# A change to a kernel

A Trainium2 kernel in raw Bass. Each change is traced through the code before it is run; then its result is given, and at the end why.

## The inputs

From the reference program:

~~~python
D_MODEL = 1024
BATCH = 1
SEQ = 512
DEPTH = 2
GRID_W = 64
CTX_LEN = 256
D_MIX = D_MODEL
D_FOURIER = D_MIX // 2
FOURIER_GROUPS = 8
FOURIER_GW = D_FOURIER // FOURIER_GROUPS
D_MLSTM = D_MIX - D_FOURIER
MLSTM_HEADS = 4
MLSTM_HD = D_MLSTM // MLSTM_HEADS
N_GATE = 4 * MLSTM_HEADS
D_IN = D_FOURIER + 2 * D_MLSTM + N_GATE
CONV_K = 3
CHUNK = 128
D_FF = 2816
N_MOD = 9
FFN_RES = 0.5
EPS = 1e-6
kernel_name = "hybrid_fourier_mlstm_macaron_dit"
_drawn_inputs = setup_inputs
def setup_inputs(seed: int = 0) -> dict:
    key = jax.random.key(seed)
    ks = jax.random.split(key, 20)
    nrm = lambda k, shape, s: jax.random.normal(k, shape, jnp.float32) * s
    forget_bias = jnp.linspace(3.0, 6.0, MLSTM_HEADS, dtype=jnp.float32)
    gb = nrm(ks[14], (DEPTH, 4, MLSTM_HEADS), 0.1)
    gb = gb + jnp.stack([jnp.zeros_like(forget_bias), forget_bias,
                         jnp.zeros_like(forget_bias), forget_bias])[None]
    return {
        "x": nrm(ks[0], (BATCH, SEQ, D_MODEL), 1.0),
        "c": nrm(ks[1], (BATCH, D_MODEL), 1.0),
        "ctx": nrm(ks[2], (BATCH, CTX_LEN, D_MODEL), 1.0),
        "c_ctx": nrm(ks[3], (D_MODEL,), 1.0),
        "w_ada": nrm(ks[4], (DEPTH, D_MODEL, N_MOD * D_MODEL), 0.5 * D_MODEL ** -0.5),
        "b_ada": nrm(ks[5], (DEPTH, N_MOD * D_MODEL), 0.02),
        "norm_w": 1.0 + nrm(ks[6], (DEPTH, 6, D_MODEL), 0.05),
        "w_ff_in": nrm(ks[7], (DEPTH, 2, D_MODEL, 2 * D_FF), D_MODEL ** -0.5),
        "w_ff_out": nrm(ks[8], (DEPTH, 2, D_FF, D_MODEL), D_FF ** -0.5),
        "w_in": nrm(ks[9], (DEPTH, D_MODEL, D_IN), D_MODEL ** -0.5),
        "w_fmix": nrm(ks[10], (DEPTH, FOURIER_GROUPS, FOURIER_GW, FOURIER_GW), FOURIER_GW ** -0.5),
        "conv_w": nrm(ks[11], (DEPTH, CONV_K, CONV_K, D_MLSTM), (CONV_K * CONV_K) ** -0.5),
        "conv_b": nrm(ks[12], (DEPTH, D_MLSTM), 0.02),
        "w_qkv": nrm(ks[13], (DEPTH, 3, MLSTM_HEADS, MLSTM_HD, MLSTM_HD), MLSTM_HD ** -0.5),
        "gate_b": gb,
        "mlstm_norm_w": 1.0 + nrm(ks[15], (DEPTH, D_MLSTM), 0.05),
        "w_out": nrm(ks[16], (DEPTH, D_MIX, D_MODEL), D_MIX ** -0.5),
    }
def setup_inputs(seed=0):
    import zlib
    import numpy as np
    out = dict(_drawn_inputs(seed))
    spreads = {}
    factors = {'conv_b': 3.072, 'mlstm_norm_w': 4.469}
    for name, (base, spread) in spreads.items():
        noise = np.random.default_rng([zlib.crc32(name.encode()), seed]).standard_normal(out[name].shape)
        drawn = base * np.exp(spread * noise) if base else spread * noise
        out[name] = __import__('jax').numpy.asarray(drawn.astype(out[name].dtype))
    for name, factor in factors.items():
        out[name] = (out[name] * factor).astype(out[name].dtype)
    return out
~~~

## The kernel

This version passes the check below. Parts that the changes do not touch are left out, as marked.

~~~python
from contextlib import ExitStack, contextmanager
import numpy as np
import concourse.bass as bass
from concourse import mybir
F32 = mybir.dt.float32
F32R = mybir.dt.float32r
BF16 = mybir.dt.bfloat16
ALU = mybir.AluOpType
ACT = mybir.ActivationFunctionType
AX_X = mybir.AxisListType.X
P = 128
D = 1024
# ... lines 13 to 18 left out
FC = D_FF // P
# ... lines 20 to 22 left out
SLOT = 2048
# ... lines 24 to 26 left out
START = 1
# ... lines 28 to 46 left out
LEAD = 4
ST = FC - LEAD
def plan():
    subs = []
    units = iter([(n, n // 4 + 4, n % 4) for n in range(4 * (DEPTH * HALVES - 4))])
    slot = hj = y = done = proj = mix = gate = fast = 0
    xn = NT
    for l in range(DEPTH):
        for j in range(3):
            kind = "mix" if j == 1 else "ffn"
# ... lines 57 to 59 left out
            k_slots = 4 if kind == "mix" else FC // 2
            s = dict(l=l, j=j, kind=kind, final=final, groups=groups, k_slots=k_slots, slot=slot, hj=hj, y=y, y_done=done,
                     xn=xn, proj=proj, mix=mix, gate=gate,
                     next=None if final else ((l, j + 1) if j < 2 else (l + 1, 0)))
            s["in_slots"] = 7 if kind == "mix" else FC + LEAD
            s["in_groups"] = [NTL // 2, NTL // 2] if final else [GT, GT]
            s["late"] = s["in_groups"][1]
            s["fast"] = kind == "ffn" and not final
            s["st"] = fast
            s["wide"] = s["in_groups"][0] * P
            s["units_in"] = [[next(units) for _ in range(n)] for n in UNITS_IN.get((l, j), [])]
            s["units_out"] = [{slot_: next(units) for slot_ in of} for of in UNITS_OUT.get((l, j), ((), ()))]
            subs.append(s)
            slot += s["in_slots"] + len(groups) * k_slots
            hj += 2 * len(groups) * k_slots
            y += sum(groups)
            done += sum(groups) - len(groups)
            xn += 0 if final else sum(groups)
            gate += 1
            if kind == "mix":
                mix += 1
            else:
                proj += FC + LEAD
                fast += 0 if final else 1
    return subs
SUBS = plan()
class Count:
    def __init__(self, eng, sem):
        self.eng, self.sem, self.n, self.term = eng, sem, 0, 0
    def mark(self, ins):
        ins.then_inc(self.sem, 1)
        self.n += 1
    def wait(self):
        self.eng.wait_ge(self.sem, self.n + self.term)
    def link(self, ins):
        self.mark(ins)
        self.wait()
    def wait_back(self, back):
        self.eng.wait_ge(self.sem, self.n - back + self.term)
    @contextmanager
    def loop(self, trips, per):
        base = self.n
        with self.eng.Fori(0, trips) as i:
            self.term = i * per
            yield i
        assert self.n - base == per, (self.n - base, per)
        self.term = 0
        self.n = base + trips * per
def scan_k(d, t):
    return (t + 2) % NT if d == 0 else NT - 1 - t
def scan_t(d, k):
# ... lines 111 to 116 stand in the diff
def head_tiles(sub):
    n = sum(sub["groups"])
    return [list(range(min(GT, n))), list(range(GT, n))]
def streams(half):
    return 1 if half >= (DEPTH - 1) * HALVES + 10 else 2
def build(nc, x_in, w_ada0, w_ada_t, c_row_in, w_ff_in, w_ff_out, w_in, w_gates, w_out, w_qkv, cvec_in, gate_b_in,
          b_col_in, nw_col_in, nw_out_in, convw_in, convb_in, hn_w_in, fmix_in, dft_l_in, dft_c_in, dft_g_in, tri_in, x_out, gate_out_rows, nm_store, out):
    ctx = ExitStack()
    with ctx:
        def sb(name, shape, dt=F32):
            return ctx.enter_context(nc.sbuf_tensor(name, shape, dt))
        inner = ExitStack()
        t13 = inner.enter_context(nc.sbuf_tensor("t13", [P, 2, 2, KC // 2, GW], F32R))
        inner.close()
        x = sb("x", [P, NT, D])
        inner = ExitStack()
        xn_hi = inner.enter_context(nc.sbuf_tensor("xn_hi", [P, KC, TOK], F32R))
        xn_lo = inner.enter_context(nc.sbuf_tensor("xn_lo", [P, KC, TOK], F32R))
        inner.close()
        arena = sb("arena", [P, XN + 2 * HG])
        hj_all = sb("hj_all", [P, 2, 4, GW], F32R)
        hj_hi, hj_lo = ([hj_all[:, a, i, :] for i in range(4)] for a in range(2))
        raw = [sb(f"raw{i}", [P, SLOT]) for i in range(2)]
        inner = ExitStack()
        w_sum = inner.enter_context(nc.sbuf_tensor("w_sum", [P, 2, 2, SLOT], F32))
        inner.close()
        w_all = sb("w_all", [P, 2, 2, SLOT], F32R)
        w_hi, w_lo = ([w_all[:, i, a, :] for i in range(2)] for a in range(2))
        acc = sb("acc", [P, 2, HB])
        junk = sb("junk", [P, D], BF16)
        silu_row = sb("silu_row", [P, 2, D])
        ada_col = sb("ada_col", [P, 4, 2])
        gate_row = sb("gate_row", [P, 2, D])
        ident = sb("ident", [P, P])
        ones = sb("ones", [P, 8])
        cvec = sb("cvec", [P, KC, 2])
        silu_c = sb("silu_c", [P, KC, 2])
        b_col = sb("b_col", [P, DEPTH * HALVES * 4])
        nw_col = sb("nw_col", [P, DEPTH, 3, KC])
        nw_out = sb("nw_out", [P, DEPTH, 3, KC])
        vecs = sb("vecs", [P, HALVES, 4, 2])
        m_scale, m_shift = silu_c, cvec
        stat = sb("stat", [P, 6, 8])
        convw = sb("convw", [P, DEPTH, HEADS, 9])
        convb = sb("convb", [P, DEPTH, HEADS])
        hn_w = sb("hn_w", [P, DEPTH, HEADS])
        gate_b = sb("gate_b", [P, DEPTH, 16])
        eps = ones[:, 1:2]
        ps = ctx.enter_context(nc.psum_tensor("ps", [P, 8, 512], F32))
        def at(off, n):
# ... lines 167 to 170 left out
        def gate_weight(par):
            both = w_hi[par][:, 0:KC * 32].rearrange("p (k a j) -> p k a j", k=KC, a=2)
            return both[:, :, 0], both[:, :, 1], raw[par][:, 0:KC * 16].rearrange("p (k j) -> p k j", k=KC)
        def hidden(sub, g, c):
            w = sub["groups"][g] * P
            src = hid_w if sub["final"] else hid[:, g]
            return src[:, c, 0:w] if isinstance(c, int) else src[:, bass.ds(c, 1), 0:w].rearrange("p a w -> p (a w)")
# ... lines 178 to 236 left out
        def gate_out(sub, f, part):
            b, col, _, wd = part
            if sub["final"]:
                src = hid_w[:, bass.ds(f, 1), col:col + wd] if not isinstance(f, int) else hid_w[:, f:f + 1, col:col + wd]
            else:
                src = hid[:, b // 2, bass.ds(f, 1), 0:wd] if not isinstance(f, int) else hid[:, b // 2, f:f + 1, 0:wd]
# ... lines 243 to 254 left out
        def small(n, which="gate", end=A_DFTG):
# ... lines 256 to 295 left out
        S = {}
        for name in (
            "c_in silu_one row_spread first_part x_late mod_made mod_act early_consts consts pool_consts ada0_used x_in "
            "w_raw0 w_raw1 w_hi w_lo w_used "
# ... lines 300 to 307 left out
        ).split():
# ... lines 309 to 311 left out
        N_SLOTS = SUBS[-1]["slot"] + SUBS[-1]["in_slots"] + SUBS[-1]["k_slots"]
# ... lines 313 to 322 left out
        def out_steps(sub, g, loop, per):
            k = sub["k_slots"]
# ... lines 325 to 342 left out
        def norm_work(sub, g, s):
# ... lines 344 to 346 left out
            if sub["kind"] == "ffn" and g == 0 and not sub["final"]:
                t = t // 2 if t % 2 == 0 else -1
                c = lo = c // 2 if c % 2 == 0 else -1
            if sub["kind"] == "mix" and g == 0:
# ... lines 351 to 354 left out
        def norm_stages(sub, g):
            if sub["kind"] == "ffn" and g == 0 and not sub["final"]:
                return 2 * sub["groups"][g] + 2
            if sub["kind"] == "mix" and g == 0:
# ... lines 359 to 366 left out
        def mixer_act(act, sub, split_w, first_out, late_split, load_constants, gate_store):
            m, n0 = sub["mix"], sub["slot"]
# ... lines 369 to 371 left out
            def evac(ch):
                n = n0 + ch // 2 + (1 if ch >= 4 else 0)
                act.wait_ge(S["w_used"], 2 * n + ch % 2 + 1 + START)
# ... lines 375 to 384 left out
            def split(s):
# ... lines 386 to 399 left out
            split(2)
            evac(2)
            evac(3)
            split(3)
            conv_silu(0)
            split(4)
# ... lines 406 to 412 left out
            split(5)
# ... lines 414 to 416 left out
            split(6)
# ... lines 418 to 425 left out
            split(7)
# ... lines 427 to 441 left out
            split(8)
# ... lines 443 to 507 left out
        def mixer_dve(dve, own, sub, split_w, first_out, gate_cols):
            m, n0, l = sub["mix"], sub["slot"], sub["l"]
# ... lines 510 to 514 left out
            def split(s):
# ... lines 516 to 535 left out
            def gates_copy():
                dve.wait_ge(S["w_used"], 2 * (n0 + 3) + START)
# ... lines 538 to 591 left out
            split(2)
            conv(0)
            split(3)
# ... lines 595 to 597 left out
            split(4)
# ... lines 599 to 601 left out
            split(5)
            gates_max()
            gates_m()
            split(6)
# ... lines 606 to 608 left out
            split(7)
# ... lines 610 to 680 left out
            dve.wait_ge(S["w_used"], 2 * (n0 + 7) + START)
            link(nc.vector.memset(vtok[:, :, HD:HV], 1.0))
            link(nc.vector.memset(cst[:, :, 0, :], 0.0))
            split(8)
# ... lines 685 to 703 left out
        def head_out(pe, sub, h, b):
            mh = 4 * sub["mix"] + h
# ... lines 706 to 711 left out
        def mixer_pe(pe, sub, turn_late, banks_free, gate_rows):
            mm = nc.tensor.matmul
            m, n0 = sub["mix"], sub["slot"]
# ... lines 715 to 717 left out
            def chunk(ch, groups):
                n = n0 + ch // 2 + (1 if ch >= 4 else 0)
                pe.wait_ge(S["w_lo"], n + 1 + START)
                if ch >= 4:
                    pe.wait_ge(S["win_evac"], 12 * m + ch - 2)
                hi = w_hi[n % 2][:].rearrange("p (k n) -> p k n", k=KC)
                lo = w_lo[n % 2][:].rearrange("p (k n) -> p k n", k=KC)
# ... lines 725 to 751 left out
            pe.wait_ge(S["w_lo"], n + 1 + START)
            both = w_hi[n % 2][:, 0:KC * 32].rearrange("p (k j) -> p k j", k=KC)
# ... lines 754 to 794 left out
            def project(h, a):
# ... lines 796 to 798 left out
                elif a == 2:
# ... lines 800 to 893 left out
        def _(sp):
            loop = plain_loop(sp)
            def load(n, par, src, width=SLOT, split=None):
                if not isinstance(n, int) or n >= 2:
                    sp.wait_ge(S["w_lo"], n - 1 + START)
                dst = raw[par][:, 0:width] if split is None else raw[par][:].rearrange("p (c n) -> p c n", c=split)
                sp.dma_start(dst, src).then_inc(S[f"w_raw{par}"], 16)
            def unit(count, half, u):
                l, h = divmod(half, HALVES)
                sp.wait_ge(S["ada_used"], 2 * count + START)
                src = w_ada_t[l].rearrange("(h u) p k -> u p h k", u=4)[u, :, h, :]
                sp.dma_start(acc[:].rearrange("p a n -> p (a n)"), src).then_inc(S["ada_raw"], 16)
            def first_half(i):
                src = w_ada0.rearrange("(k p) n -> p k n", p=P)[:, :, i * HB:(i + 1) * HB]
                sp.dma_start(ada0(i), src).then_inc(S["ada_first"][i], 16)
            def last_columns():
                src = w_ada0.rearrange("(k p) n -> p k n", p=P)[:, :, 3 * HB + 2 * P:4 * HB]
                sp.dma_start(ada0_part(), src).then_inc(S["ada_first"][2], 16)
            def first_units(i, units):
                for u in units:
                    sp.dma_start(ada0_t(i)[:, u, :], w_ada_t[0, 4 * i + u]).then_inc(S["ada0_raw"][4 * (i - 2) + u], 16)
            def load_x(tiles, name):
                for t in tiles:
                    sp.dma_start(x[:, t, :], x_in[t]).then_inc(S[name], 16)
            def maxima_store(sub):
                m = sub["mix"]
                sp.wait_ge(S["g_rows"], m + 1)
                for d in range(2):
                    for t in range(NT):
                        p0 = d * 32 + 4 * scan_k(d, t)
                        sp.dma_start(nm_store[:, d, t, :], m_row[p0:p0 + 4]).then_inc(S["nm_st"], 16)
            def maxima_load(sub, h):
                k, n_out = 4 * sub["mix"] + h, sum(sub["groups"])
                if h == 0:
                    sp.wait_ge(S["nm_st"], 16 * 2 * NT * (sub["mix"] + 1))
                    sp.wait_ge(S["w_used"], 2 * (sub["slot"] + 7) + START)
                    sp.wait_ge(S["dft_in"], 32 * (sub["mix"] + 1))
                elif h > 1:
                    sp.wait_ge(S["io_mm"], 2 * (k - 1))
                sp.dma_start(wt(h)[:, :, 0:n_out, :], nm_store[h:h + 1, :, 0:n_out, :].to_broadcast([P, 2, n_out, P])).then_inc(S[f"nm_in{h % 2}"], 16)
            sp.dma_start(cvec[:], cvec_in).then_inc(S["c_in"], 16)
            first_half(0)
            for dst, src in ((b_col[:], b_col_in), (nw_col[:], nw_col_in)):
                sp.dma_start(dst, src).then_inc(S["early_consts"], 16)
            first_units(2, (0, 1))
            first_half(1)
            first_units(2, (2,))
            load_x(range(GT), "x_in")
            first_units(2, (3,))
            first_units(3, range(2))
            last_columns()
            load(0, 0, w_ff_in[0, 0, 0])
            load_x(range(GT, NT), "x_late")
            load(1, 1, w_ff_in[0, 0, 1])
            for dst, src in ((nw_out[:], nw_out_in), (convw[:], convw_in), (convb[:], convb_in), (hn_w[:], hn_w_in), (gate_b[:], gate_b_in)):
                sp.dma_start(dst, src).then_inc(S["consts"], 16)
            for sub in SUBS:
                l, j, n0 = sub["l"], sub["j"], sub["slot"]
                par0 = n0 % 2
                if sub["kind"] == "ffn":
                    for k in range(LEAD):
                        if n0 + k > 1:
                            load(n0 + k, (par0 + k) % 2, w_ff_in[l, j // 2, k])
                    w = w_ff_out[l, j // 2].rearrange("(s c p) n -> s p c n", c=2, p=P)
                    ahead = range(LEAD, FC + LEAD)
                    load(n0 + LEAD, (par0 + LEAD) % 2, w_ff_in[l, j // 2, 0])
                    for k in ahead:
                        if k + 1 in ahead:
                            load(n0 + k + 1, (par0 + k + 1) % 2, w_ff_in[l, j // 2, k + 1 - LEAD])
                        if k == LEAD and sub["fast"] and sub["st"]:
                            sp.wait_ge(S["xs"], sub["xn"])
                            for t in range(NT):
                                sp.dma_start(x_out[t], x[:, t, :]).then_inc(S["xs_out"], 16)
                        if k == FC + LEAD - 1:
                            load(n0 + sub["in_slots"], (par0 + sub["in_slots"]) % 2, w[0], split=2)
                        if sub["fast"] and k >= 2 * LEAD:
                            for what in sub["units_in"][k - 2 * LEAD]:
                                unit(*what)
                else:
                    src = w_in[l].rearrange("(k p) n -> p k n", p=P)
                    for s in range(7):
                        if s == 2:
                            load(n0 + 2, par0, w_gates[l], KC * 16)
                        else:
                            c0 = (D // 2, 3 * D // 4, 0, 0, D // 4, D, 5 * D // 4)[s]
                            load(n0 + s, (par0 + s) % 2, src[:, :, c0:c0 + 256], split=KC)
                    w = w_out[l].rearrange("(s c p) n -> s p c n", c=2, p=P)
                for g in range(len(sub["groups"])):
# ... lines 982 to 989 stand in the diff
                                sp.wait_ge(S["xs_out"], 16 * NT * sub["st"])
                            for t in range(NT):
                                sp.dma_start(x[:, t, :], (x_out if sub["st"] else x_in)[t]).then_inc(S["x_back"], 16)
                        if sub["kind"] == "mix" and g == 0 and s == 1:
                            maxima_store(sub)
                            maxima_load(sub, 0)
                            maxima_load(sub, 1)
                        if sub["kind"] == "mix" and g == 0 and s == 2:
                            maxima_load(sub, 2)
                            maxima_load(sub, 3)
                        if held is not None:
                            unit(*held)
                        held = what
            for p_ in range(NTL):
                sp.wait_ge(S["x_new"], SUBS[-1]["y"] + p_ + 1)
                sp.dma_start(out[p_], x[:, p_, :]).then_inc(S["out_dma"], 16)
            sp.wait_ge(S["out_dma"], 16 * NTL)
        @block.gpsimd
        def _(pool):
            nc.gpsimd.memset(ones[:, 0:1], 1.0)
            nc.gpsimd.memset(eps, EPS)
            nc.gpsimd.memset(ident[:], 0.0).then_inc(S["pool_consts"], 1)
            pool.wait_ge(S["pool_consts"], 1)
            nc.gpsimd.affine_select(out=ident[:], in_=ident[:], compare_op=ALU.not_equal, fill=1.0, base=0,
                                    pattern=[[-1, P]], channel_multiplier=1).then_inc(S["pool_consts"], 1)
            steps = Count(pool, S["fold"])
            def fold(sub, h):
                fold_tmp = junk[:].bitcast(F32)
                lat, low = mixT[:, 1, h, :], mixT[:, 0, h, :]
                w0 = sub["groups"][0] * P
                q, n = NTL * P // 4, NTL * P // 2
                def at_tok(i, count, back=False):
                    src, j = (low, i) if i < w0 else (lat, i - w0)
                    return src[:, j:j - count if j >= count else None:-1] if back else src[:, j:j + count]
                up, down = at_tok(1, q - 1), at_tok(n - 1, q - 1, True)
                up2, down2 = at_tok(n + 1, q - 1), at_tok(2 * n - 1, q - 1, True)
                t_ = [fold_tmp[:, i * q:i * q + q - 1] for i in range(4)]
                spare = [fold_tmp[:, i * q + q - 1:i * q + q] for i in range(2)]
                pool.wait_ge(S["win_evac"], 12 * sub["mix"] + 4 + h + 1)
                if steps.n:
                    steps.wait()
                nc.gpsimd.tensor_tensor(t_[0], up, down2, ALU.add)
                nc.gpsimd.tensor_tensor(t_[1], down, up2, ALU.add)
                nc.gpsimd.tensor_tensor(t_[2], up, down2, ALU.subtract)
                nc.gpsimd.tensor_tensor(t_[3], down, up2, ALU.subtract)
                for i in range(2):
                    ins = nc.gpsimd.tensor_tensor(spare[i], at_tok(i * q, 1), at_tok(n + i * q, 1), ALU.add)
                steps.mark(ins)
                steps.wait()
                for i in range(2):
# ... lines 1040 to 1057 left out
                pool.sem_inc(S["folded"], 1)
            def select(sub, h):
                n_out = sum(sub["groups"])
                pool.wait_ge(S[f"nm_in{h % 2}"], 16 * (HEADS // 2 * sub["mix"] + h // 2 + 1))
                if h:
                    pool.wait_ge(S["cst_sb"], 2 * (HEADS * sub["mix"] + h) - 1)
# ... lines 1064 to 1073 left out
            def sums(sub, q, par, first=False, second=False):
                n, tq = q + (sub["slot"] + 2 * LEAD), q + ST * sub["st"]
                a11, a12, a21, a22 = (raw[par][:, i * HB:(i + 1) * HB] for i in range(4))
                s21 = s_sum(sub["slot"] % 2, first)
                pool.wait_ge(S[f"w_raw{par}"], n * 8 + (16 - 8 * par))
                if second:
                    pool.wait_ge(S["w_used"], 2 * (sub["slot"] + 2 * LEAD) + START)
                elif not first:
# ... lines 1082 to 1089 left out
            pool.wait_ge(S["w_hi"], 1)
            pool.wait_ge(S["w_lo"], START)
            nc.gpsimd.tensor_tensor(w_lo[0][:, 0:SLOT], raw[0][:], w_hi[0][:, 0:SLOT].bitcast(F32), ALU.subtract).then_inc(S["w_lo"], 1)
            pool.wait_ge(S["x_in"], 16 * GT)
            pool.wait_ge(S["x_late"], 16 * (NT - GT))
            for sub in SUBS:
                if sub["kind"] == "ffn":
# ... lines 1097 to 1103 left out
                if sub["kind"] == "mix":
# ... lines 1105 to 1109 left out
        def _(act):
            loop = plain_loop(act)
            def split_w(n, par, narrow=False):
                if isinstance(n, int) and n >= N_SLOTS:
                    return
                act.wait_ge(S[f"w_raw{par}"], n * 8 + (16 - 8 * par))
                if not isinstance(n, int) or n >= 2:
                    act.wait_ge(S["w_used"], n * 2 - 2 + START)
                dst, src = gate_weight(par)[::2] if narrow else (w_hi[par], raw[par][:])
                nc.scalar.activation(dst, src, ACT.Copy).then_inc(S["w_hi"], 1)
            def hj(sub, g, c, hs, b):
                if g == 0:
                    if sub["kind"] == "ffn":
                        act.wait_ge(S["h_done"], sub["proj"] + sub["in_slots"] if sub["final"] else c + (sub["proj"] + LEAD + 1))
                    elif c < HEADS:
                        act.wait_ge(S["f_sb"], HEADS * sub["mix"] + c + 1)
                    else:
                        act.wait_ge(S["mix_done"], HEADS * sub["mix"] + c - HEADS + 1)
                act.wait_ge(S["w_used"], hs - 3 + START)
                w = sub["groups"][g] * P
                nc.scalar.activation(split_h(sub, b)[0][:, 0:w], hidden(sub, g, c), ACT.Copy).then_inc(S["hj_hi"], 1)
            def stage(sub, g, s):
                tiles, y0, x0 = tiles_of(sub)[g], sub["y"] + g * sub["groups"][0], sub["xn"] + g * sub["groups"][0]
                a, b, _, c, _ = norm_work(sub, g, s)
                if sub["kind"] == "mix":
# ... lines 1135 to 1166 left out
            def square_y(sub, g, i):
                n_end = sub["slot"] + sub["in_slots"] + (g + 1) * sub["k_slots"]
                if i < sub["groups"][g] - 1:
                    act.wait_ge(S["y_done"], sub["y_done"] + g * (sub["groups"][0] - 1) + i + 1)
                else:
                    act.wait_ge(S["w_used"], 2 * n_end + START)
# ... lines 1173 to 1193 left out
            def load_constants(sub):
                l, j = sub["l"], sub["j"]
                if sub["kind"] == "mix":
# ... lines 1197 to 1215 left out
            def first_out(sub):
                nb = sub["slot"] + sub["in_slots"]
                for c in range(2):
                    hj(sub, 0, c, 2 * nb + c, nb % 2 * 2 + c)
# ... lines 1220 to 1244 left out
            act.sem_inc(S["modded"], 1)
# ... lines 1246 to 1251 left out
            def gate_silu(sub, k, n, f, s, groups):
                act.wait_ge(S["w_used"], n * 2 + 2 + START)
# ... lines 1254 to 1293 left out
            def pair_hi(sub, i, r, first=False):
                par0 = sub["slot"] % 2
                ins = nc.scalar.activation(pair_out(par0, i, 0), pair_raw(par0, i, raw[r], first), ACT.Copy)
                ins.then_inc(S["w_hi" if i == 3 else "q_hi"], 1)
            def copy_out(sub, i, bank_):
                nc.scalar.activation(fast_tmp(sub, i), ps[:, bank_, 0:sub["wide"]], ACT.Copy).then_inc(S["snap"], 1)
            def fast_in(sub):
                n0, st = sub["slot"], ST * sub["st"]
                par0, n1 = n0 % 2, n0 + 2 * LEAD
                for k, n, f, s in tail_steps(sub):
                    if k < 2 * LEAD - 1:
                        split_w(n + 1, (par0 + s + 1) % 2)
                    else:
                        act.wait_ge(S[f"w_raw{par0}"], n1 * 8 + (16 - 8 * par0))
                        act.wait_ge(S["w_used"], 2 * (n1 - 1) + START)
# ... lines 1309 to 1319 left out
                act.wait_ge(S["w_used"], 2 * n1 + START)
# ... lines 1321 to 1323 left out
                t_hi(sub, 4, 6)
                for q, s in fast_steps(sub, loop, 0):
                    tq, n = q + st, q + n1
                    a, d, b = fast_banks(s)
                    r = (par0 + s + 1) % 2
                    last = isinstance(q, int) and q == ST - 1
                    act.wait_ge(S["prod"], tq * 6 + 1)
                    copy_out(sub, 2 * s, a)
                    if not last:
                        act.wait_ge(S[f"w_raw{r}"], (n + 1) * 8 + (16 - 8 * r))
                        act.wait_ge(S["prod"], tq * 6 + 2)
                        pair_hi(sub, 0, r)
                    act.wait_ge(S["prod"], tq * 6 + 3)
                    copy_out(sub, 2 * s + 1, a)
                    act.wait_ge(S["h_done"], n - n0 + sub["proj"])
                    act.wait_ge(S["prod"], tq * 6 + 4)
                    copy_out(sub, 4, b)
                    if not last:
                        act.wait_ge(S["s_sum"], tq * 2 + 3)
                        pair_hi(sub, 1, r)
                    else:
                        split_w(n + 1, par0)
                    act.wait_ge(S["c11"], tq + 1)
                    nc.scalar.activation(fast_tmp(sub, 2 * s), fast_tmp(sub, 2 * s), ACT.Silu).then_inc(S["silu11"], 1)
                    act.wait_ge(S["prod"], tq * 6 + 6)
                    if not last:
                        act.wait_ge(S["s_sum"], tq * 2 + 4)
                        pair_hi(sub, 2, r)
                    elif not sub["final"]:
                        first_out(sub)
                    act.wait_ge(S["c12"], tq + 1)
                    nc.scalar.activation(fast_tmp(sub, 2 * s + 1), fast_tmp(sub, 2 * s + 1), ACT.Silu).then_inc(S["silu"], 1)
                    if not last:
                        act.wait_ge(S["w_used"], n * 2 + 2 + START)
                        pair_hi(sub, 3, r)
            prev = None
            for sub in SUBS:
                l, j, n0 = sub["l"], sub["j"], sub["slot"]
                par0 = n0 % 2
                if sub["kind"] == "ffn":
                    lead(prev, sub)
                    if sub["final"]:
                        gate_store(sub, 2)
                        act.wait_ge(S["gate_st"], 16 * (sub["gate"] + 1))
                    fast_in(sub)
                else:
                    to_mixer(prev, sub)
                    mixer_act(act, sub, split_w, first_out, lambda i: late_split(prev, sub, i), load_constants, gate_store)
                for g in range(len(sub["groups"])):
                    nb = n0 + sub["in_slots"] + g * sub["k_slots"]
# ... lines 1374 to 1380 stand in the diff
                            act.wait_ge(S["x_new"], sub["y"] + 1)
                            prenorm_stat(sub["xn"], 0, 0)
                    done = 0
                    for s, n, par, what, st in out_steps(sub, g, loop, 0):
                        more = not (isinstance(s, int) and s == sub["k_slots"] - 1)
                        ahead = (pb + par + 1) % 2
# ... lines 1387 to 1397 stand in the diff
                            if s:
                                gate_load(sub)
                            elif sub["kind"] == "ffn" and not sub["final"]:
                                gate_store(sub, 6)
                        if st is not None:
                            stage(sub, 0, st)
                            done = st + 1
                if sub["final"]:
                    evacuate(sub, 0)
                for s in range(done, norm_stages(sub, 0)):
                    stage(sub, 0, s)
                if sub["final"]:
                    break
                prev = sub
        @block.vector
        def _(dve):
            own = Count(dve, S["dve"])
            dve.sem_inc(S["w_lo"], START)
            dve.sem_inc(S["ada_used"], START)
            def split_w(n, par, narrow=False):
                if isinstance(n, int) and n >= N_SLOTS:
                    return
                dve.wait_ge(S["w_hi"], n + 1)
                if not isinstance(n, int) or n >= 2:
                    dve.wait_ge(S["w_used"], n * 2 - 2 + START)
                hi, lo, src = gate_weight(par) if narrow else (w_hi[par], w_lo[par], raw[par][:])
                nc.vector.tensor_tensor(lo, src, hi.bitcast(F32), ALU.subtract).then_inc(S["w_lo"], 1)
            def hj(sub, g, c, q, hs, b):
                w = sub["groups"][g] * P
                hi, lo = split_h(sub, b)
                dve.wait_ge(S["hj_hi"], q + 1)
                dve.wait_ge(S["w_used"], hs - 3 + START)
                nc.vector.tensor_tensor(lo[:, 0:w], hidden(sub, g, c), hi[:, 0:w].bitcast(F32), ALU.subtract).then_inc(S["hj_lo"], 1)
            def unit(count, half, u):
                n_streams = streams(half)
                if u == 0:
                    dve.wait_ge(S["fin_read"], half)
                dve.wait_ge(S["ada_raw"], count * 16 + 16)
                for s in range(n_streams):
                    dve.wait_ge(S["ada_used"], count * 2 + (s + START))
                    ins = nc.vector.scalar_tensor_tensor(out=junk[:], in0=acc[:].rearrange("p a n -> p (a n)"), scalar=1.0,
                                                         in1=silu_row[:, s, :], op0=ALU.mult, op1=ALU.mult,
                                                         accum_out=ada_col[:, u, s:s + 1])
                    ins.then_inc(S["ada_used"], 2 // n_streams)
                if u == 3:
                    finish_units(half, half % HALVES, count + 1)
            def add_bias(h, hl, src):
                bias = b_col[:, bass.ds(h * 4, 4)].unsqueeze(2).to_broadcast([P, 4, 2])
                dst = vecs[:, bass.ds(hl, 1), :, :].rearrange("p a c s -> p (a c) s")
                nc.vector.tensor_tensor(dst, src, bias, ALU.add).then_inc(S["fin_read"], 1)
            def finish_units(h, hl, units):
                dve.wait_ge(S["ada_used"], units * 2 + START)
# ... lines 1450 to 1453 left out
            def gate_cols(sub):
# ... lines 1455 to 1458 left out
                nc.vector.scalar_tensor_tensor(out=half, in0=half, scalar=0.5 if sub["kind"] == "ffn" else 1.0, in1=nw, op0=ALU.mult,
# ... lines 1460 to 1491 left out
            def stage(sub, g, s):
                tiles, y0, x0 = tiles_of(sub)[g], sub["y"] + g * sub["groups"][0], sub["xn"] + g * sub["groups"][0]
                a, b, _, c, lo = norm_work(sub, g, s)
                if sub["kind"] == "mix":
# ... lines 1496 to 1531 left out
            def first_out(sub):
                nb = sub["slot"] + sub["in_slots"]
                for c in range(2):
                    hj(sub, 0, c, sub["hj"] + c, 2 * nb + c, nb % 2 * 2 + c)
# ... lines 1536 to 1576 left out
            dve.sem_inc(S["mod_made"], 1)
# ... lines 1578 to 1582 left out
            dve.wait_ge(S["w_lo"], 1 + START)
# ... lines 1584 to 1634 left out
            def pair_lo(sub, q, i, r, first=False):
                par0, tq = sub["slot"] % 2, q + ST * sub["st"]
                if i == 3:
                    dve.wait_ge(S["w_hi"], q + (sub["slot"] + 2 * LEAD + 1))
# ... lines 1639 to 1642 left out
                ins.then_inc(S["w_lo" if i == 3 else "q_lo"], 1)
            def fast_in(sub):
# ... lines 1645 to 1674 left out
                for q in range(ST):
# ... lines 1676 to 1680 left out
                    last = q == ST - 1
                    g_h, u_h = fast_tmp(sub, 2 * s), fast_tmp(sub, 2 * s + 1)
                    dve.wait_ge(S["snap"], tq * 3 + 1)
                    dve.wait_ge(S["prod"], tq * 6 + 2)
                    nc.vector.tensor_tensor(g_h, g_h, ps[:, d, 0:w], ALU.add).then_inc(S["c11"], 1)
                    if not last:
                        pair_lo(sub, q + 1, 0, r)
                    if units:
                        unit(*units[0])
                    dve.wait_ge(S["snap"], tq * 3 + 3)
                    dve.wait_ge(S["prod"], tq * 6 + 5)
                    nc.vector.tensor_tensor(p5, p5, ps[:, a, 0:w], ALU.add).then_inc(S["c22"], 1)
                    if not last:
                        pair_lo(sub, q + 1, 1, r)
                    else:
                        split_w(n + 1, par0)
                    dve.wait_ge(S["prod"], tq * 6 + 6)
                    nc.vector.tensor_tensor(u_h, u_h, ps[:, b, 0:w], ALU.add).then_inc(S["c12"], 1)
                    if not last:
                        pair_lo(sub, q + 1, 2, r)
                    elif not sub["final"]:
                        first_out(sub)
                    if len(units) > 1:
                        unit(*units[1])
                    dve.wait_ge(S["silu11"], tq + 1)
                    dve.wait_ge(S["w_used"], n * 2 + 2 + START)
                    nc.vector.tensor_tensor(fast_out(sub, 0, f), g_h, ps[:, a, 0:w], ALU.mult)
                    dve.wait_ge(S["silu"], n - n0 + (sub["proj"] + 1))
                    dve.wait_ge(S["c22"], tq + 1)
                    nc.vector.tensor_tensor(fast_out(sub, 1, f), u_h, p5, ALU.mult).then_inc(S["h_done"], 1)
                    if not last:
                        pair_lo(sub, q + 1, 3, r)
            prev = None
            for sub in SUBS:
                l, j, n0 = sub["l"], sub["j"], sub["slot"]
                par0 = n0 % 2
                if sub["kind"] == "ffn":
                    lead(prev, sub)
                    if sub["final"]:
                        gate_cols(sub)
                    fast_in(sub)
                else:
                    to_mixer(prev, sub)
                    mixed = mixer_dve(dve, own, sub, split_w, first_out, gate_cols)
                if sub["next"]:
                    if sub["kind"] == "ffn":
                        gate_cols(sub)
                    make_mod(*sub["next"])
                for g in range(len(sub["groups"])):
                    nb = n0 + sub["in_slots"] + g * sub["k_slots"]
                    q0 = sub["hj"] + g * 2 * sub["k_slots"]
# ... lines 1732 to 1738 stand in the diff
                            prenorm_rs(sub["xn"], 0)
                    done = 0
                    for s, n, par, what, st in out_steps(sub, g, own.loop, 0):
# ... lines 1742 to 1752 stand in the diff
                            unit(*what)
                        if st is not None:
                            stage(sub, 0, st)
                            done = st + 1
                if sub["final"]:
                    evacuate(sub, 0)
                for s in range(done, norm_stages(sub, 0)):
                    stage(sub, 0, s)
                if sub["final"]:
                    break
                prev = sub
        @block.tensor
        def _(pe):
            loop = plain_loop(pe)
            mm = nc.tensor.matmul
            pe.sem_inc(S["w_used"], START)
            def project_in(sub, n, par, b, groups=(0, 1)):
                pe.wait_ge(S["w_lo"], n + 1 + START)
                hi = w_hi[par][:].rearrange("p (c k n) -> p k c n", k=KC, c=2)
                lo = w_lo[par][:].rearrange("p (c k n) -> p k c n", k=KC, c=2)
                for c in range(2):
                    for k in range(KC):
                        for i, (w, xx) in enumerate(((hi, xn_hi), (hi, xn_lo), (lo, xn_hi))):
                            for part, col, t0, wd in in_parts(sub, groups):
                                ins = mm(ps[:, 4 * b + part + c, col:col + wd], w[:, k, c, :], xx[:, k, t0:t0 + wd],
                                         start=(k == 0 and i == 0), stop=(k == KC - 1 and i == 2))
                ins.then_inc(S["w_used"], 2)
            def product(par0, block_, xx, bank_, start):
                i = 2 * (block_ // 2)
                hi, lo = (w[:, (block_ - i) * HB:(block_ - i + 1) * HB] for w in pair_at(par0, block_ // 2))
                for k in range(4):
                    c = slice(k * P, (k + 1) * P)
                    for a, (w, x_) in enumerate(((hi, xx[0]), (hi, xx[1]), (lo, xx[0]))):
                        ins = mm(ps[:, bank_, 0:xx[0].shape[-1]], w[:, c], x_[:, k, :], start=start and k == 0 and a == 0,
                                 stop=k == 3 and a == 2, skip_group_check=True)
                return ins
            def fast_slot(sub, q, s):
                n0, tq = sub["slot"], q + ST * sub["st"]
                par0, n = n0 % 2, q + (n0 + 2 * LEAD)
                a, d, b = fast_banks(s)
                pe.wait_ge(S["h_done"], q + (sub["proj"] + 2 * LEAD - 1))
                pe.wait_ge(S["q_lo"], tq * 3 + 1)
                product(par0, 0, x_block(sub, 0, 0), a, True).then_inc(S["prod"], 1)
                product(par0, 1, x_block(sub, 1, 0), d, True).then_inc(S["prod"], 1)
                pe.wait_ge(S["q_lo"], tq * 3 + 2)
                pe.wait_ge(S["t_lo"], 4 * sub["st"] + 2)
                pe.wait_ge(S["snap"], tq * 3 + 1)
                product(par0, 2, t_block(sub, 2), a, False).then_inc(S["prod"], 1)
                product(par0, 3, t_block(sub, 1), b, True).then_inc(S["prod"], 1)
                pe.wait_ge(S["q_lo"], tq * 3 + 3)
                pe.wait_ge(S["t_lo"], 4 * sub["st"] + 3)
# ... lines 1804 to 1807 left out
                pe.wait_ge(S["w_lo"], n + 1 + START)
# ... lines 1809 to 1811 left out
            def project_out(sub, g, s, n, par, q0, first, last):
                halves = [split_h(sub, 2 * par + c) for c in range(2)]
                hi = w_hi[par][:].rearrange("p (c n) -> p c n", c=2)
                lo = w_lo[par][:].rearrange("p (c n) -> p c n", c=2)
                pe.wait_ge(S["w_lo"], n + 1 + START)
# ... lines 1817 to 1823 left out
                n_tiles = sub["groups"][g]
                if last or (first and g == 1):
                    pe.wait_ge(S["hj_lo"], s * 2 + (q0 + 2))
# ... lines 1827 to 1836 left out
                for c in range(2):
                    pe.wait_ge(S["hj_lo"], s * 2 + (q0 + c + 1))
                    opening = sub["kind"] == "mix" and first and c == 0
                    for i in ((1, 2, 0) if n_tiles == 3 else (1, 0)) if opening else range(n_tiles):
                        if opening:
                            heads = HEADS * (sub["mix"] + 1)
# ... lines 1843 to 1917 left out
            for sub in SUBS:
                n0 = sub["slot"]
                par0 = n0 % 2
                if sub["kind"] == "ffn":
# ... lines 1922 to 1935 left out
                for g in range(len(sub["groups"])):
                    nb = n0 + sub["in_slots"] + g * sub["k_slots"]
                    q0 = sub["hj"] + g * 2 * sub["k_slots"]
                    pb = nb % 2
                    done = 0
                    for s, n, par, what, st in out_steps(sub, g, loop, 0):
                        dyn = not isinstance(s, int)
                        project_out(sub, g, s, n, (pb + par) % 2, q0,
                                    first=(not dyn and s == 0), last=(not dyn and s == sub["k_slots"] - 1))
                        if sub["kind"] == "mix" and g == 0 and s == 1:
                            head_out(pe, sub, HEADS - 1, 6)
                        if sub["kind"] == "ffn" and not sub["final"] and g == 0 and not dyn and s == 0:
# ... lines 1948 to 2027 left out
~~~

## The check

Each version is built for the chip and then run in the instruction-level simulator with its race detector on. The run must end, and the outputs must be finite and agree with the reference within bounds. A version can fail by a data race, a semaphore race, a deadlock, NaN or inf, wrong values, a read of memory that it has not written, or a refusal by the build. The simulator fills memory that was never written with NaN and refuses most reads of bytes that still belong to an earlier tile.

## Change 1, to the kernel above

~~~diff
--- before.py
+++ after.py
@@ -111,6 +111,22 @@
     return (k + 4) % NT if d == 0 else NT - 1 - k
 def scan_col(d, k, h):
     return d * 32 + k * 4 + h
+KEPT = 2
+KEEP = ('mix', 'ffn')
+def kept(sub, g, s):
+    return g == 1 and sub["kind"] in KEEP and isinstance(s, int) and s < KEPT
+def kept_next(sub, g, s):
+    if isinstance(s, int) and s == sub["k_slots"] - 1:
+        return g + 1 < len(sub["groups"]) and kept(sub, g + 1, 0)
+    return isinstance(s, int) and kept(sub, g, s + 1)
+def out_row(sub, g, s):
+    if g == 0 or sub["kind"] not in KEEP:
+        return s
+    return s + (sub["k_slots"] - KEPT) if kept(sub, g, s) else s - KEPT
+def out_chunk(sub, g, s, u):
+    if kept(sub, g, s) or isinstance(s, int):
+        return 2 * out_row(sub, g, s) + u
+    return s * 2 + (u - 2 * KEPT * (g == 1 and sub["kind"] in KEEP))
 def tiles_of(sub):
     first = sub["groups"][0]
     return [list(range(first)), list(range(first, sum(sub["groups"])))]
@@ -982,8 +998,11 @@
                     pb = (n0 + sub["in_slots"] + g * sub["k_slots"]) % 2
                     held = None
                     for s, n, par, what, st in out_steps(sub, g, loop, 0):
-                        if sub["kind"] == "mix" or g or not isinstance(s, int) or s:
-                            load(n, (pb + par) % 2, w[s], split=2)
+                        if kept(sub, g, s):
+                            sp.wait_ge(S["w_lo"], n - 1 + START)
+                            sp.sem_inc(S[f"w_raw{(pb + par) % 2}"], 16)
+                        elif sub["kind"] == "mix" or g or not isinstance(s, int) or s:
+                            load(n, (pb + par) % 2, w[out_row(sub, g, s)], split=2)
                         if sub["fast"] and g == 0 and isinstance(s, int) and s == 1:
                             sp.wait_ge(S["prod"], 6 * ST * (sub["st"] + 1) - 1)
                             if sub["st"]:
@@ -1374,7 +1393,7 @@
                     pb = nb % 2
                     if g or sub["final"]:
                         for c in range(2):
-                            hj(sub, g, c, 2 * nb + c, 2 * pb + c)
+                            hj(sub, g, out_chunk(sub, g, 0, c), 2 * nb + c, 2 * pb + c)
                     if g == 1:
                         evacuate(sub, 0)
                         if sub["kind"] == "mix":
@@ -1387,11 +1406,13 @@
                         if sub["kind"] == "mix" and g and 0 < s < sub["groups"][0]:
                             prenorm_scale(sub["xn"] + s, s, s)
                         if more:
-                            hj(sub, g, s * 2 + 2, n * 2 + 2, 2 * ahead)
-                        if sub["kind"] == "ffn" or g or s:
+                            hj(sub, g, out_chunk(sub, g, s + 1, 0), n * 2 + 2, 2 * ahead)
+                        if kept_next(sub, g, s):
+                            act.sem_inc(S["w_hi"], 1)
+                        elif sub["kind"] == "ffn" or g or s:
                             split_w(n + 1, ahead)
                         if more:
-                            hj(sub, g, s * 2 + 3, n * 2 + 3, 2 * ahead + 1)
+                            hj(sub, g, out_chunk(sub, g, s + 1, 1), n * 2 + 3, 2 * ahead + 1)
                         if sub["kind"] == "mix" and g and s == 0:
                             prenorm_scale(sub["xn"], 0, 0)
                         if g == 0 and isinstance(s, int) and s < 2:
@@ -1732,7 +1753,7 @@
                     pb = nb % 2
                     if g or sub["final"]:
                         for c in range(2):
-                            hj(sub, g, c, q0 + c, 2 * nb + c, 2 * pb + c)
+                            hj(sub, g, out_chunk(sub, g, 0, c), q0 + c, 2 * nb + c, 2 * pb + c)
                     if g == 1:
                         evacuate(sub, 0)
                         if sub["kind"] == "mix":
@@ -1742,11 +1763,13 @@
                         more = not (isinstance(s, int) and s == sub["k_slots"] - 1)
                         ahead = (pb + par + 1) % 2
                         if more:
-                            hj(sub, g, s * 2 + 2, s * 2 + (q0 + 2), n * 2 + 2, 2 * ahead)
-                        if sub["kind"] == "ffn" or g or s:
+                            hj(sub, g, out_chunk(sub, g, s + 1, 0), s * 2 + (q0 + 2), n * 2 + 2, 2 * ahead)
+                        if kept_next(sub, g, s):
+                            dve.sem_inc(S["w_lo"], 1)
+                        elif sub["kind"] == "ffn" or g or s:
                             split_w(n + 1, ahead)
                         if more:
-                            hj(sub, g, s * 2 + 3, s * 2 + (q0 + 3), n * 2 + 3, 2 * ahead + 1)
+                            hj(sub, g, out_chunk(sub, g, s + 1, 1), s * 2 + (q0 + 3), n * 2 + 3, 2 * ahead + 1)
                         if sub["kind"] == "mix" and g == 0 and s == 1:
                             mixed(HEADS - 1)
                         if what is not None:
~~~

### Trace

1. Hunks in order.
- Helpers: `KEPT = 2`, `KEEP`, `kept`, `kept_next`, `out_row`, `out_chunk`. Pure index arithmetic on (sub, g, s).
- SP out loop: for kept slots, the load into `raw[par]` becomes `wait_ge(S["w_lo"], n - 1 + START)` plus `sem_inc(S["w_raw.."], 16)`. Other loads take row `out_row`.
- ACT, start of a group: the `hj` chunk is `out_chunk(sub, g, 0, c)`.
- ACT, out loop: chunks go through `out_chunk`. Where `kept_next`, `split_w(n + 1, ahead)` becomes `act.sem_inc(S["w_hi"], 1)`.
- DVE, start of a group and out loop: the same remapping. `split_w` becomes `dve.sem_inc(S["w_lo"], 1)`.
- PE is unchanged.

2. Do parity and rows agree? For ffn, k_slots = FC // 2 = 11 (22 hidden chunks). Group 0 uses slots nb..nb+10, and group 1 starts at nb+11.
- Group 1 s=0 has parity (nb+11)%2 = (nb+9)%2, so it finds row 9. `out_row` gives 0 + 11 - 2 = 9.
- s=1 gives row 10, which slot nb+10 left in the other half.
- s=2 gives row 0 and s=10 gives row 8, so every row is used once.
- For mix, k=4: s=0,1,2,3 give rows 2,3,0,1, with parity (nb+4)%2 = (nb+2)%2.
Rows and buffers match.

3. Do the hidden chunks match the rows? For s=0, u=0,1, `2 * out_row + u` gives 18, 19 for row 9. A register s gives `s * 2 + (u - 4)` in group 1, so s=5 gives 6, 7 and row 3. In group 0 the subtraction is 0, the old value. In a passing step the caller gives `s + 1`, so (s+1)*2 equals the old s*2+2. The hj counters and `hs` remain by step, and PE waits on `s * 2 + (q0 + c + 1)`. Consistent.

4. Are chunks 18 to 21 of group 1 written before their now earlier read? ACT's group-0 `hj` at the last slot waits for `h_done` of c=21, and a step of DVE's fast loop increments `h_done` after both `fast_out(sub, 0, f)` and `fast_out(sub, 1, f)`. ACT reaches group 1 only after that. For mix, c=7 waits `mix_done` to 4m+4. Whether each `mix_done` increment covers every tile stands in lines that are left out. The ffn case is closed by the `h_done` wait.

5. Are kept weights overwritten between the groups? Between the groups, a write of `w_hi[par]` needs a `split_w`. The next after slots nb+9, nb+10 is for nb+13, and it waits `w_used >= n * 2 - 2 + START` = 2(nb+13)-2+START, that is, slots through nb+11 consumed. So row 9 is held until its second use. Whether `evacuate` borrows these buffers is not printed.

6. The dynamic loop: `kept` needs an int s. `kept_next(sub, 1, 0)` tests the literal 1, while SP tests the s it receives. If `out_steps` made s=1 of group 1 a register, SP would load where ACT skips. `out_steps` is left out, so this remains undecided and carries no weight.

7. SP's `w_raw` increment. For kept slot n, the wait `w_lo >= n - 1 + START` covers slot n-2's split, which itself came after that load's 16 through ACT's wait on `w_raw`. So no DMA on that semaphore is in flight when the 16 is added. Slot n+2 waits for a total 16 higher than that, reached only with its own DMA. The Trainium skill's DMA page warns of two in-flight DMAs sharing a semaphore, and only one is in flight here. Closed.

8. ACT's `w_hi` increment. Let n = nb+10, the last slot of ffn group 0.
- At s=9, ACT issues the activation for slot n, whose `.then_inc(S["w_hi"], 1)` brings the count from n to n+1 on completion.
- It then issues `hj` for the second chunk, with hs = 2n+1 and a wait `w_used >= 2n - 2 + START`. `split_w(n)` already had that same wait, so it adds nothing.
- At s=10, `more` is false, so no `hj` and no wait precede the branch. `kept_next(sub, 0, 10)` is true, giving `act.sem_inc(S["w_hi"], 1)`.
Question: what holds this increment behind the activation of slot n? That activation runs over 2048 columns. The Trainium skill's PSUM page says a sequencer instruction waits only for earlier engine instructions to be dispatched, not completed, and that an increment on a separate sequencer instruction is no completion signal. No printed wait on `w_hi` or `hj_hi` stands on ACT between the two.

9. Who could be fooled? DVE's `split_w(n)` runs `dve.wait_ge(S["w_hi"], n + 1)` and then reads `hi = w_hi[par]`. The value n+1 can be made by activation n, or by the standalone increment while activation n is still running. Two different increments can meet one wait. Before the change every later `w_hi` increment was an activation's completion, in FIFO order, so value n+1 named slot n alone.

10. DVE's `w_lo` increment has the same form. At s=9 DVE issues the subtraction for slot n with `then_inc(S["w_lo"], 1)`, then a second `hj`. At s=10 it runs `dve.sem_inc(S["w_lo"], 1)`. The `hj` waits `hj_hi` and `w_used >= 2n - 2 + START`, neither of which is the completion of the subtraction. A `unit` between them may include a wait on DVE's own `ada_used`, but only where `what` is present. PE's `project_out` waits `w_lo >= n + 1 + START` for slot n, which, where no such wait covers the subtraction, slot n's subtraction or the kept increment can meet.

11. Does timing or another line close this? PE at slot n-1 does many matmuls, so its read of slot n probably comes late, and stale data is less likely than a flagged ordering. DVE's `split_w(n)` follows ACT's activation closely and has no such slack. The second kept increment (group 1, s=0) follows `evacuate` and `hj`, and its predecessor is itself a standalone increment. The exposed one is the first, at the end of group 0. The mix group has the same shape at s=2, 3.

12. Could raw be overwritten early? For N = nb+13, SP waits `w_lo >= N - 1 + START`. Even with both kept increments counted early, at most slot N-3's subtraction could be outstanding, and `raw[par]` was last read at N-4. DVE's FIFO puts N-4 first. Safe.

13. Deadlock? Each kept slot gives 16 to `w_raw`, 1 to `w_hi` and 1 to `w_lo`, as a normal slot does, so later totals are all reachable.

14. Weighing. Data mapping, totals and buffer lifetime hold. The fault met first is on `w_hi` at the end of group 0 of the first ffn: a bare increment not ordered with the pending completion increment while DVE waits for n+1. The `w_lo` case with PE is next, where no `unit` wait on `ada_used` covers the subtraction. If the simulator retires `sem_inc` in order behind the engine's earlier work, the version would pass, and the printed lines do not settle that. The forecast is a semaphore race, with moderate confidence.

Verdict before the run: it fails with a semaphore race (chance of passing: 42 in 100).

### Result

The version failed with a semaphore race.

~~~text
SemaphoreRace: Activation (I-1851) increments semaphore 114:s_w_hi from 37 to 38 and is not ordered after DVE (I-4971)'s wait for it >= 36, which can be met by Activation (I-1838) (incremented it to 36) and also by this update: on hardware the wait may pass after either.
~~~

## Trying a fix

Steps 8 and 9 found it: ACT's bare `w_hi` increment, 37 to 38 for kept slot 37, can help meet DVE's wait for 36 (slot 35). Each bare increment must follow the completions before it, so ACT waits on `w_hi` first, and DVE likewise on `w_lo` (step 10).

~~~diff
--- before.py
+++ after.py
@@ -1409,4 +1409,5 @@
                             hj(sub, g, out_chunk(sub, g, s + 1, 0), n * 2 + 2, 2 * ahead)
                         if kept_next(sub, g, s):
+                            act.wait_ge(S["w_hi"], n + 1)
                             act.sem_inc(S["w_hi"], 1)
                         elif sub["kind"] == "ffn" or g or s:
@@ -1766,4 +1767,5 @@
                             hj(sub, g, out_chunk(sub, g, s + 1, 0), s * 2 + (q0 + 2), n * 2 + 2, 2 * ahead)
                         if kept_next(sub, g, s):
+                            dve.wait_ge(S["w_lo"], n + 1 + START)
                             dve.sem_inc(S["w_lo"], 1)
                         elif sub["kind"] == "ffn" or g or s:
~~~

Before a kept slot n + 1, `w_hi` totals n + 1 and `w_lo` totals n + 1 + START, all from work already issued on ACT and DVE. The new waits are therefore reachable and put each bare increment after every increment that an earlier wait counted. SP's bare 16 already follows its `w_lo` wait. The risk left is in `out_steps`, if step 1 of group 1 is a register, and in the buffers `evacuate` uses; both are left out. Chance of passing: 82 in 100.

The patched version passed the check.

The pass confirms the mapping, the totals and the absence of a reported race; it was not run on a chip. The patch cures the fault, giving up ACT's and DVE's freedom to run ahead of those completions. At step 0 of group 1 the waits hold nothing new. No run tested the `w_lo` hunk alone. "all from work already issued on ACT and DVE" is false: Pool makes slot 0's `w_lo` increment.

## Why change 1 failed

The rule that decides the case is on the Trainium skill's PSUM page: a sequencer instruction waits only for the dispatch of earlier engine work. An increment that a wait did not count is safe when it is ordered after that wait or after the increments that the wait counted; the bare `w_hi` increment here is ordered after neither.

Before the change each increment of the loop on `w_hi` was an activation's own completion, in queue order. By the skill's rule a chip could be harmed: DVE could subtract a half-written `w_hi[par]`. How often is not run.

The trace in hindsight. The forecast was right. Step 8 decided it, and step 9 drew the two-increment conclusion.

Step 14 says "while DVE waits for n+1". With n = 36 that is 37, while the reported wait belongs to `split_w(35)`. The trace looked only at the last activation, while the one before it is equally unproven.

Step 7 is false in one clause for slot 60 of change 1, the second kept slot of the first mix. SP's wait for 59 + START need not cover slot 58's split, because slot 59's bare `w_lo` increment can be counted in place of that subtraction. No DMA is in flight all the same, since ACT waited for slot 58's load before its own bare increment. The patch orders DVE's bare increment after the subtraction, so there the wait does cover it.

Step 14's open doubt whether the simulator "retires `sem_inc` in order" does not decide the case: the race detector does not assume so. The `w_lo` fault of step 10 was not reported, so no run shows it by itself; the patched version orders that increment as well. Steps 4, 5 and 6 left doubts on unprinted lines; the patched version keeps that mapping and passes.

To carry over. When skipped work is replaced by a bare `sem_inc` on a semaphore that engine completions also count, check that it is ordered after each wait that does not count it, or after the increments which that wait counts. A wait on the same queue for the count of every earlier completion is one way; the mere issue of that work is not enough.
